# A change to a kernel

A Trainium2 kernel in raw Bass. Each change is traced through the code before it is run; then its result is given, and at the end why.

## The inputs

From the reference program:

~~~python
D_MODEL = 1024
BATCH = 1
SEQ = 256
DEPTH = 2
N_MIXERS = 2
N_RWKV_LAYERS = (DEPTH + 1) // 2
N_ATTN_LAYERS = DEPTH // 2
RMS_EPS = 1e-6
N_MOD = 6
RWKV_HEAD = 64
RWKV_HEADS = D_MODEL // RWKV_HEAD
D_DECAY_LORA = 64
D_AAA_LORA = 64
D_GATE_LORA = 128
RWKV_GN_EPS = 64e-5
N_DIRS = 2
N_SHIFT_MIX = 6
ATTN_GROUPS = ((128, 1), (512, 4), (2048, 16))
N_GROUPS = len(ATTN_GROUPS)
ATTN_HEADS = 8
ATTN_HEAD_DIM = D_MODEL // ATTN_HEADS
QKV_WIDTH = N_GROUPS * 3 * ATTN_HEADS * ATTN_HEAD_DIM
Q_BLOCK = 64
NEG_INF = -1e30
N_EXPERT_GROUPS = 4
EXPERTS_PER_GROUP = 8
TOP_K_INNER = 2
D_EXPERT = D_MODEL // 4
PLE_DIM = 256
HEAD_DIM = 64
DIFF_HEADS = 4
DSA_HEADS = 8
IDX_HEADS = 8
IDX_DIM = 64
TOPK_MAX = 256
N_GROUPS_2 = 4
TOP_K_IN_GROUP = 2
D_EXPERT_2 = 256
ROPE_THETA = 500000.0
ROT_DIM = HEAD_DIM // 4
Q_BLOCK_2 = 128
LN_EPS = 1e-5
NEG_INF_2 = -1e30
ALPHA = (2 * DEPTH) ** 0.25
BETA = (8 * DEPTH) ** -0.25
DIFF_WIDTH = DIFF_HEADS * 2 * HEAD_DIM
def setup_inputs(seed=0):
    out = dict(first_inputs(seed))
    for name, value in second_inputs(seed + 1).items():
        if name != "x":
            out[name + "_2"] = value
    return out
def setup_inputs(seed=0):
    import zlib
    import numpy as np
    out = dict(_drawn_inputs(seed))
    spreads = {}
    factors = {'norm_tm_g': 3.221,
     'rw_ln_w': 4.915,
     'rw_ln_b': 5.738,
     'moe_router_g_b': 4.126,
     'moe_router_e_b': 4.551,
     'diff_subln_g_2': 8.0,
     'ln1_g_2': 3.022,
     'ln1_b_2': 2.935,
     'b_route_group_2': 8.0,
     'b_route_expert_2': 6.328,
     'ln2_g_2': 3.303,
     'ln2_b_2': 3.112}
    for name, (base, spread) in spreads.items():
        noise = np.random.default_rng([zlib.crc32(name.encode()), seed]).standard_normal(out[name].shape)
        drawn = base * np.exp(spread * noise) if base else spread * noise
        out[name] = __import__('jax').numpy.asarray(drawn.astype(out[name].dtype))
    for name, factor in factors.items():
        out[name] = (out[name] * factor).astype(out[name].dtype)
    return out
~~~

## The kernel

This version passes the check below. Parts that the changes do not touch are left out, as marked.

~~~python
import math
from contextlib import ExitStack
import numpy as np
import concourse.bass as bass
from concourse import mybir
F32 = mybir.dt.float32
I32 = mybir.dt.int32
ALU = mybir.AluOpType
ACT = mybir.ActivationFunctionType
X = mybir.AxisListType.X
MUL, ADD, SUB, MAX = ALU.mult, ALU.add, ALU.subtract, ALU.max
P = 128
T, D = 256, 1024
TILES = T // P
K8 = D // P
DEPTH = 2
# ... lines 17 to 24 left out
HALF = 512
# ... lines 26 to 31 left out
EXPERTS = N_GROUPS * PER_GROUP
F = 256
ROUNDS, WIDE = 11, 4
CAP = P // WIDE
EX = (WIDE - 1) * ROUNDS
# ... lines 37 to 40 left out
W_IN_HALVES = [SEG["dq"], SEG["dk"], SEG["dv"], SEG["sq"], SEG["sk"], SEG["sv"]] + [SEG["ga"] + j * HALF for j in range(4)]
# ... lines 42 to 45 left out
ALPHA = (2 * DEPTH) ** 0.25
# ... lines 47 to 49 left out
        self.sem, self.base = sem, 0
# ... lines 51 to 54 left out
class Chain:
    def __init__(self, sem):
        self.sem, self.n = sem, 0
    def mark(self, ins):
        self.n += 1
        ins.then_inc(self.sem, 1)
    def link(self, eng, ins):
        self.mark(ins)
# ... lines 63 to 66 left out
    def take(self, n):
        assert self.at + n <= self.width, (self.at + n, self.width)
        v = self.buf[:, self.at:self.at + n]
        self.at += n
        return v
class Core:
    pass
def plan_streams(a):
# ... lines 75 to 80 left out
    def moe(layer, i, gate, up, down):
# ... lines 82 to 85 left out
        def first(q, ws=range(WIDE - 1)):
            for e, w in ((w * ROUNDS + q, w) for w in ws):
                if e < EXPERTS:
                    for half, v in enumerate((g, u)):
                        units.append(v[e])
                        tags.append((f"{'gu'[half]}{layer}", e))
                        places.append(("first", (WIDE - 1) * q + w, half))
        def second(q, ws=range(WIDE - 1)):
            for e, w in ((w * ROUNDS + q, w) for w in ws):
                if e < EXPERTS:
                    units.append(d[e])
                    tags.append((f"d{layer}", e))
                    places.append(("second", (WIDE - 1) * q + w, 0))
        first(0)
        first(1, (1, 2))
        second(1, (1, 2))
# ... lines 102 to 109 stand in the diff
    def conditions(i, spans):
        return jobs(a["ada_w"][i], [(j * D, D) for j in spans])
    def woven(name, main, i, places, each):
        side = conditions(i, LATER)
        units, tags = [], []
        for m, u in enumerate(main):
            units.append(u)
            tags.append((name, m))
# ... lines 118 to 123 left out
    for i in range(DEPTH):
# ... lines 125 to 139 left out
    for i in range(DEPTH):
        plan.append(("taken", SCRATCH))
        plan.append((f"win{i}", jobs(a["w_in_2"][i], [(SEG["iq"], SEG["ga"] - SEG["iq"])]) +
                     jobs(a["w_in_2"][i], [(c0, HALF) for c0 in W_IN_HALVES], per=4)))
# ... lines 144 to 149 left out
        units = moe(DEPTH + i, i, a["w_exp_gate_2"], a["w_exp_up_2"], a["w_exp_down_2"])
        plan += [(f"moe{DEPTH + i}", *(v[:6] for v in units)), ("hold", 0), (f"moe{DEPTH + i}", *(v[6:] for v in units))]
    return plan
def make_core(nc, ctx, a):
# ... lines 154 to 162 left out
    k.gate_row = sb("gate_rows", [P, 2, D])
# ... lines 164 to 169 left out
    k.ada_cols = sb("condition_columns", [P, DEPTH, 8, K8])
    k.desc = sb("descending", [P, PER_GROUP])
    k.places = sb("places", [P, PLACES])
    k.stat = sb("statistics", [P, 64])
    k.cos = sb("cos", [P, TILES, ROT // 2])
    k.sin = sb("sin", [P, TILES, ROT // 2])
    k.ps = ctx.enter_context(nc.psum_tensor("ps", [P, 8, HALF], F32))
# ... lines 177 to 179 left out
    k.used, k.used_second = sem("units_used"), sem("second_layers_used")
# ... lines 181 to 184 left out
        Signal(sem(n)) for n in ("small_landed", "early_landed", "router_landed", "stored"))
# ... lines 186 to 189 left out
        Signal(sem(n)) for n in ("ada_read", "ada_made", "ada_moved", "ada_rows", "lora_landed", "norm_ready", "ada_landed"))
# ... lines 191 to 193 left out
        Signal(sem(name)) for name in (
            "columns_moved", "rotated", "turned_in", "features_moved", "index_made", "index_moved", "units_scored",
            "units_scaled", "units_exp", "units_mixed", "units_turned", "units_moved", "units_valued", "units_out",
            "branch_ready"))
# ... lines 198 to 202 left out
    (k.slots_built, k.gated_built, k.taken, k.taken_act, k.taken_vec, k.turned, k.hidden_moved, k.gated_moved, k.silu_ready,
     k.hidden_ready, k.out_half, k.out_moved0, k.out_moved1) = (
        Signal(sem(name)) for name in (
            "slots_built", "gated_built", "tokens_taken", "taken_by_scalar", "taken_by_vector", "turned", "hidden_moved",
            "gated_moved", "silu_ready", "hidden_ready", "out_half", "out_moved0", "out_moved1"))
    (k.route_logits, k.route_turned, k.route_ranks, k.route_steps, k.route_exp, k.route_rows, k.route_constants,
     k.embed_turned, k.embed_ready, k.gates_ready) = (
        Signal(sem(name)) for name in (
            "route_logits", "route_turned", "route_ranks", "route_steps", "route_exponents", "route_rows", "route_constants",
            "embed_turned", "embed_ready", "gates_ready"))
    k.over_landed = [sem(f"overflow_landed{i}") for i in range(2 * DEPTH)]
    k.over_turn = [sem(f"overflow_turn{i}") for i in range(2 * DEPTH)]
# ... lines 215 to 222 left out
        Signal(sem(name)) for name in ("squares_ready", "bonus_ready", "variance_ready", "roots_ready",
                                       "output_ready"))
    k.plan, k.starts, k.stops, n = [], {}, [], 0
    k.slots, k.last, k.rounds, ring = [], [-1] * BESIDE.stop, [0] * BESIDE.stop, range(SLOTS)
    k.at, k.freed, k.turn = {}, [], {}
    for name, units, *tags in plan_streams(a):
# ... lines 229 to 242 left out
        def take(at, sem_, count):
            k.slots.append((at, k.last[at], k.rounds[at]))
            k.last[at] = len(k.slots) - 1
            k.rounds[at] += 1
            k.freed.append((sem_, count))
        if len(tags) == 2:
            layer = int(name[3:])
            if layer not in k.turn:
                age = lambda at: k.last[at]
                k.turn[layer] = (sorted(range(0, 8, 2), key=age) + [*BESIDE[0:4:2]],
                                 sorted(range(8, SLOTS), key=age) + [*BESIDE[4:]])
            for kind, m, half in tags[1]:
                if kind == "first":
                    take(k.turn[layer][0][m % 6] + half, k.used, start + 2 * m + half + 1)
                else:
                    take(k.turn[layer][1][m % 6], k.used_second, EXPERTS * layer + m + 1)
# ... lines 259 to 278 left out
def ahead(k, sp, end, most=None):
# ... lines 280 to 283 left out
    if most is not None:
# ... lines 285 to 299 left out
def project_tokens(k, pe, units, xT, rows, width, set_, per=2, ready=None, tile_done=None, tiles=(0, 1), release=None):
    halves = [(0, min(HALF, width))] + ([(HALF, width - HALF)] if width > HALF else [])
    for u in range(rows // per):
        landed(k, pe, units[u])
        if ready is not None:
            ready(u)
        w = unit(k, units[u], width, per)
        def product(kk, tile):
            s = per * u + kk
            for h, (c0, n) in enumerate(halves):
                mm = pe.matmul(k.ps[:, set_ * 4 + tile * 2 + h, 0:n], xT[:, s, tile * P:(tile + 1) * P],
                               w[:, kk, c0:c0 + n], start=(s == 0), stop=(s == rows - 1))
                if release is not None and (kk, tile, h) == (0, 0, 0) and release(u):
                    mm.then_inc(k.used, release(u))
            return mm
        if tile_done is None or u + 1 < rows // per:
# ... lines 316 to 325 left out
def project_features(k, pe, units, xT, rows, set_, ready=None, release=None):
    for u in range(rows // 2):
        landed(k, pe, units[u])
        if ready is not None:
            ready(u)
        w = unit(k, units[u], D)
        for kk in range(2):
            s = 2 * u + kk
            for m in range(K8):
# ... lines 335 to 337 left out
                if release is not None and (kk, m) == (0, 0) and release(u):
# ... lines 339 to 353 left out
        mm = pe.matmul(k.ps[:, bank_, m * K8 + s:m * K8 + s + 1], acc[:, s:D:K8], ones, start=True, stop=True)
    mm.then_inc(k.ada_made.sem, 1)
def condition_rows(k, pe, acc, bank_):
    ones = k.desc[:, PER_GROUP - 1:PER_GROUP].to_broadcast([P, P])
    for h in range(2):
        mm = pe.matmul(k.ps[:, bank_ + h, :], ones, acc[:, h * HALF:(h + 1) * HALF], start=True, stop=True)
    mm.then_inc(k.ada_made.sem, 1)
def condition_halves(k, pe, acc, bank_):
    ones = k.desc[:, PER_GROUP - 1:PER_GROUP].to_broadcast([P, 32])
    for h in range(2):
        mm = pe.matmul(k.ps[32 * h:32 * h + 32, bank_, :], ones, acc[:, h * HALF:(h + 1) * HALF], start=True, stop=True,
# ... lines 365 to 369 left out
def condition_out(k, link, vec, i, norm, bank_, m, spans):
    for n, j in enumerate(spans):
        src = k.mod[:, j, :] if bank_ is None else k.ps[:, bank_, (m + n) * K8:(m + n + 1) * K8]
# ... lines 373 to 376 left out
def load_gate_bias(k, eng, i, rows, landed_):
    for g in range(2):
        for h in range(2):
            c0, r = (3 * g + 2) * D + h * HALF, 32 * (2 * g + h)
            eng.dma_start(rows[r:r + 1, :], k.a["ada_b"][i:i + 1, c0:c0 + HALF]).then_inc(landed_.sem, 16)
def add_gate_bias(vec, link, acc, rows, g):
    for h in range(2):
        r, c = 32 * (2 * g + h), slice(h * HALF, (h + 1) * HALF)
# ... lines 385 to 408 left out
def opening_phase(k, b):
# ... lines 410 to 428 left out
    for i in range(DEPTH):
# ... lines 430 to 434 left out
    with k.nc.Block() as block:
# ... lines 436 to 442 left out
        def _(pool):
            link = lambda ins: k.pool_chain.link(pool, ins)
# ... lines 445 to 461 left out
        def _(pe):
# ... lines 463 to 469 left out
            for m in range(4, 8):
                landed(k, pe, n0 + m)
                w = unit(k, n0 + m, D)
                for kk in range(2):
                    s = 2 * (m - 4) + kk
                    for h in range(2):
                        r = 32 * (2 * kk + h)
                        mm = pe.matmul(k.ps[r:r + 32, 5, :], k.cond[:, s:s + 1].to_broadcast([P, 32]),
                                       w[:, kk, h * HALF:(h + 1) * HALF], start=(m == 4), stop=(m == 7),
# ... lines 479 to 483 left out
            for s in range(K8):
                for h in range(2):
                    mm = pe.matmul(k.ps[h * CH:(h + 1) * CH, 4, K8 + s:K8 + s + 1], accs[1][:, s:HALF:K8], pick[:, h:h + 1],
# ... lines 487 to 489 left out
        def _(vec):
            link = lambda ins: k.vec_chain.link(vec, ins)
# ... lines 492 to 527 left out
            link(vec.tensor_copy(accs[1][:, 0:HALF], k.ps[:, 5, :]))
# ... lines 529 to 544 left out
        def _(act):
            link = lambda ins: k.act_chain.link(act, ins)
# ... lines 547 to 589 left out
def to_features_phase(k, src, dst, rows, end, norm=None, loaded=0, first=None):
# ... lines 591 to 594 left out
    with k.nc.Block() as block:
# ... lines 596 to 599 left out
        def _(act):
            if norm is not None:
# ... lines 602 to 604 left out
            for s in range(shared, rows):
                t = k.ps[:, s // 2, (s % 2) * T:(s % 2 + 1) * T]
                if norm is None:
                    k.act_chain.mark(act.activation(dst[:, s, :], t, ACT.Copy))
# ... lines 609 to 613 left out
        def _(pe):
            if first is not None:
                condition_columns(k, pe, first[1], 4, 1)
            if norm is not None:
                keep_awake(k, pe, 6, 8 if first is not None else 19)
# ... lines 619 to 621 left out
            transposes(k, pe, src if norm is None else xn, rows, 0).then_inc(k.pe_done.sem, 1)
            if norm is not None:
                keep_awake(k, pe, 6, 7)
        @block.vector
        def _(vec):
            link = lambda ins: k.vec_chain.link(vec, ins)
            if norm is not None:
# ... lines 629 to 634 left out
                if first is not None:
# ... lines 636 to 643 left out
            for s in range(shared):
                t = k.ps[:, s // 2, (s % 2) * T:(s % 2 + 1) * T]
                if norm is None:
# ... lines 647 to 653 left out
    if first is not None:
        k.ada_made.close(2)
    if norm is not None:
        k.vec_done.close(2)
        k.act_done.close(1)
def residual_phase(k, name, xT, which, first=()):
    n0 = k.starts[name]
    with k.nc.Block() as block:
        @block.sync
        def _(sp):
            ahead(k, sp, n0 + 4 + 4 * len(first))
        @block.tensor
        def _(pe):
            project_tokens(k, pe, range(n0, n0 + 4), xT, K8, D, 0, tile_done=k.tile_done)
            if first:
                pe.wait_ge(k.used, n0 + 4)
            for m in range(4 * len(first)):
                pe.wait_ge(k.ada_read.sem, k.ada_read.at(m + 1))
                pe.sem_inc(k.used, 1)
                if m == 3:
                    condition_columns(k, pe, first[0], 4, 0)
                    keep_awake(k, pe, 6, 10)
            if not first:
                keep_awake(k, pe, 6, 11)
        @block.vector
        def _(vec):
            link = lambda ins: k.vec_chain.link(vec, ins)
            def conditions(units):
                for m in units if first else ():
# ... lines 683 to 695 left out
def v3(ap, a, n):
    return ap.rearrange("p (a n) -> p a n", a=a)
STAGES = tuple(2 ** s for s in range(1, int(math.log2(CH)) + 1))
FS = 256
# ... lines 700 to 752 left out
def rwkv_project_phase(k, b):
# ... lines 754 to 759 left out
    with k.nc.Block() as block:
# ... lines 761 to 768 left out
        def _(act):
# ... lines 770 to 772 left out
            for j, dst in enumerate((b.rT, b.kT, b.v)):
# ... lines 774 to 777 left out
                act.activation(dst, bank(k, 4 * (j % 2), 4).rearrange("p (t d) -> p t d", t=dst.shape[1]),
                               ACT.Copy).then_inc(k.act_done.sem, 1)
            act.wait_ge(k.ada_made.sem, k.ada_made.at(4))
            act.activation(k.gate_row[:, :, :], v3(bank(k, 4, 4), 2, D), ACT.Copy).then_inc(k.ada_moved.sem, 1)
# ... lines 782 to 784 left out
            act.activation(b.ta, k.ps[:, 1, 0:T], ACT.Copy).then_inc(k.act_done.sem, 1)
# ... lines 786 to 913 left out
def rwkv_jobs():
    place, made, moved, settled, turn = {}, [0, 0], [0, 0], {}, 0
# ... lines 916 to 934 left out
def rwkv_mix_phase(k, b):
# ... lines 936 to 956 left out
    extra = c.take(2 * TILES * FS)
# ... lines 958 to 998 left out
    with k.nc.Block() as block:
# ... lines 1000 to 1241 left out
        def _(act):
# ... lines 1243 to 1248 left out
            def move_bonus(n):
                job_made(act, "bonus", 0, n)
                act.activation(bonus[:, n % 3], job_bank("bonus", 0, n)[:, 0:16], ACT.Copy).then_inc(move_done("bonus", 0, n), 1)
# ... lines 1252 to 1258 left out
            def move_tokens(kind, z, n):
                job_made(act, kind, z, n)
                dst = {"at": aw[:, z, :, 0], "bt": lq[:, z, :, 2], "kt": ktok[:, z]}[kind]
                act.activation(dst.rearrange("p (q o) n -> p q o n", q=2),
                               job_bank(kind, z, n).rearrange("p (o q n) -> p q o n", q=2, n=CH),
                               ACT.Copy).then_inc(move_done(kind, z, n), 1)
            def move_inverse(z, n, i):
                products(act, z, n, at_inv(i))
                act.activation(inv[:, z].rearrange("p o n -> p (o n)"), k.ps[:, 4 * z + 1, :],
                               ACT.Copy).then_inc(k.inverse_ready[z].sem, 1)
# ... lines 1269 to 1271 left out
            def move_inverse_t(n, i):
                products(act, 1, n, at_invt(i))
                act.activation(invT[:, 1].rearrange("p o n -> p (o n)"), k.ps[:, 4, :],
                               ACT.Copy).then_inc(k.inverse_t_ready[1].sem, 1)
# ... lines 1276 to 1280 left out
            for n in range(NB):
# ... lines 1282 to 1318 left out
                for z in range(2):
                    products(act, z, n, MV)
                    act.activation(aw[:, z, :, 1], v3(k.ps[:, 4 * z + 2, :], 8, CH), ACT.Copy).then_inc(k.values_ready[z].sem, 1)
                for z in range(2):
                    products(act, z, n, W)
                    act.activation(wg[:, z, 4:8].rearrange("p o w n -> p (o w n)"), k.ps[:, 4 * z + 1, :],
                                   ACT.Copy).then_inc(k.solved_ready[z].sem, 1)
                for z in range(2):
# ... lines 1327 to 1330 left out
                    for par in range(2):
                        act.activation(y[:, z, par], k.ps[:, 4 * z + par, 0:256].rearrange("p (m t n) -> p m t n", m=2, t=TILES),
                                       ACT.Copy).then_inc(k.output_copied[z].sem, 1)
            finish_roots(NB - 1)
        @block.vector
        def _(vec):
            link = lambda ins: k.vec_chain.link(vec, ins)
# ... lines 1338 to 1386 left out
            def finish_squares(n):
                link(vec.tensor_tensor(extra, ysb, ysb, MUL))
            def finish_variances(n):
                link(vec.tensor_reduce(var, per_head(extra), X, ADD))
# ... lines 1391 to 1402 left out
            def finish_extra(n):
                job_moved(vec, "bonus", 0, n)
                for z in range(2):
                    mark(vec.tensor_tensor(extra.rearrange("p (z t h n) -> p z t h n", z=2, t=TILES, n=HN)[:, z],
# ... lines 1407 to 1410 left out
            def finish_sum(n):
                link(vec.tensor_tensor(ysb, ysb, extra, ADD))
            def finish_gates(n):
                for z in range(2):
                    job_made(vec, "gate", z, n)
                    vec.tensor_tensor(ysb[:, z * HALF:(z + 1) * HALF], ysb[:, z * HALF:(z + 1) * HALF], job_bank("gate", z, n),
# ... lines 1417 to 1545 left out
def router_loads(k, i):
# ... lines 1547 to 1550 left out
    if i < DEPTH:
# ... lines 1552 to 1557 left out
    else:
        j = i - DEPTH
# ... lines 1560 to 1564 left out
def load_router(k, eng, i):
    if i < 2 * DEPTH:
        for dst, src in router_loads(k, i):
            eng.dma_start(dst, src).then_inc(k.router_landed.sem, 16)
def route_parts(k, i, logits_at, ranks_at):
    a = k.a
    first = i < DEPTH
    NR = N_GROUPS + EXPERTS
    c = Carver(k.region, k.region_w)
    k.key, k.gate = (c.take(ROUNDS * TILES * WIDE).rearrange("p (q t w) -> p q t w", q=ROUNDS, t=TILES) for _ in range(2))
    k.over = v3(c.take(TILES * EXPERTS), EXPERTS, TILES)
    k.count = c.take(1).bitcast(I32)
    k.spare = v3(c.take(2 * ROUNDS), 2, ROUNDS).bitcast(I32)
    k.xm = c.take(TILES * D).rearrange("p (t s m) -> p t s m", t=TILES, s=K8)
    k.moe_end = c.at
    before, ones, weigh = (c.take(P) for _ in range(3))
# ... lines 1581 to 1584 left out
    largest, spare = c.take(ROUNDS), v3(c.take(2 * ROUNDS), 2, ROUNDS)
# ... lines 1586 to 1591 left out
    m0, mm, pg, m1, m2, ex, w1, w2 = (cols[:, j, :] for j in range(8))
# ... lines 1593 to 1614 left out
    def ranks(pe):
        pe.wait_ge(k.route_steps.sem, k.route_steps.at(3))
        pe.wait_ge(k.route_constants.sem, k.route_constants.at(1))
        if first:
# ... lines 1619 to 1624 left out
    def start_sums(pe):
        pe.wait_ge(k.route_steps.sem, k.route_steps.at(4))
        for b in range(4):
            pe.matmul(k.ps[:, b, :], k.ident[:, :] if first else weigh, k.x[:, b // 2, (b % 2) * HALF:(b % 2 + 1) * HALF],
                      start=True, stop=True)
    def copy_rows(act):
        for tile in range(TILES):
            k.act_chain.mark(act.activation(k.xm[:, tile], k.x[:, tile].rearrange("p (m s) -> p s m", s=K8), ACT.Copy))
        act.wait_ge(k.act_chain.sem, k.act_chain.n)
    def move_rows(act):
        act.wait_ge(k.route_turned.sem, k.route_turned.at(1))
        act.activation(k.xm.rearrange("p t s m -> p (t s m)"), bank(k, 4, 4), ACT.Copy).then_inc(k.route_rows.sem, 1)
# ... lines 1637 to 1641 left out
    def constants(pool):
        link = lambda ins: k.pool_chain.link(pool, ins)
        link(pool.memset(ones, 1.0))
        if not first:
# ... lines 1646 to 1653 left out
        link(pool.iota(order_.bitcast(I32), pattern=[[1, WIDE - 1], [0, ROUNDS]], base=0, channel_multiplier=0))
        for z in range(2):
            for w in range(WIDE - 1):
                for odd in range(2):
                    link(pool.memset(slots_of[:, z, w * ROUNDS + odd:(w + 1) * ROUNDS:2], float(k.turn[i][z][3 * odd + w])))
        pool.sem_inc(k.route_constants.sem, 1)
    def choose(vec):
        link = lambda ins: k.vec_chain.link(vec, ins)
# ... lines 1662 to 1681 left out
        link(vec.scalar_tensor_tensor(out=e2, in0=oh1, scalar=-BIG, in1=sel, op0=MUL, op1=ADD))
# ... lines 1683 to 1711 left out
        link(vec.scalar_tensor_tensor(out=above, in0=totals, scalar=float(WIDE), in1=order_, op0=MUL, op1=ADD))
        link(vec.tensor_reduce(largest, by_round(above), X, MAX))
        link(vec.tensor_tensor(by_round(pick), by_round(above),
                               largest.rearrange("p (q a) -> p q a", a=1).to_broadcast([P, ROUNDS, WIDE - 1]), ALU.is_equal))
# ... lines 1716 to 1722 left out
        link(vec.scalar_tensor_tensor(out=other, in0=other, scalar=float(CAP), in1=each(pick), op0=SUB, op1=MUL))
        link(vec.tensor_reduce(k.key[:, :, :, 0], by_round(other), X, ADD))
        link(vec.tensor_scalar(limit, pick, float(CAP), float(CAP), MUL, ADD))
# ... lines 1726 to 1731 left out
    def close():
# ... lines 1733 to 1735 left out
        if first:
# ... lines 1737 to 1822 left out
def experts_phase(k, i, extra=None):
    a = k.a
    j = i % DEPTH
    wg, wu, wd = ((a["moe_w_gate"], a["moe_w_up"], a["moe_w_down"]) if i < DEPTH else
                  (a["w_exp_gate_2"], a["w_exp_up_2"], a["w_exp_down_2"]))
    wg = wg[j].rearrange("g e (p k) f -> (g e) p (k f)", k=K8)
    wu = wu[j].rearrange("g e (p k) f -> (g e) p (k f)", k=K8)
    wd = wd[j].rearrange("g e (p r) n -> (g e) p (r n)", r=2)
# ... lines 1831 to 1839 stand in the diff
    c.at = KEPT
    over_w = v3(c.take(3 * SLOT), 3, SLOT)
    over_silu, over_hid, over_hidT = (v3(c.take(TILES * F), TILES, F) for _ in range(3))
    landed_, turn_ = k.over_landed[i], k.over_turn[i]
    OVER_STEPS = 7
    def experts_of(q):
        return [e for e in range(q, EXPERTS, ROUNDS)]
    def slot(kind, e, width=1):
# ... lines 1848 to 1854 left out
    seconds_used = lambda q: EXPERTS * i + min((WIDE - 1) * (q + 1), EXPERTS)
    def wait_pair(eng, sig, q):
        eng.wait_ge(sig.sem, sig.at(q + 1))
    def first_layer_done(eng, q):
        eng.wait_ge(k.used, firsts_used(q))
    def column(v, q):
        return v[:, q].rearrange("p t (w n) -> p t w n", n=1).to_broadcast([P, TILES, WIDE, CAP])
# ... lines 1862 to 1866 left out
    with k.nc.Block() as block:
# ... lines 1868 to 1878 left out
        def _(pe):
            def general(e):
# ... lines 1881 to 1894 left out
                mm.then_inc(turn_, 1)
                pe.wait_ge(turn_, OVER_STEPS * e + 7)
                w = v3(over_w[:, 2], 2, D)
                for r in range(2):
                    for tile in range(TILES):
                        for h in range(2):
                            mm = pe.matmul(k.ps[:, 2 * tile + h, :], over_hidT[:, r, tile * P:(tile + 1) * P],
                                           w[:, r, h * HALF:(h + 1) * HALF], start=False, stop=True, skip_group_check=True)
# ... lines 1903 to 1908 stand in the diff
                                       slots[:, tile].rearrange("p w n -> p (w n)"), start=(tile == 0), stop=(tile == 1))
                    if s % 4 == 3:
                        mm.then_inc(k.taken.sem, 1)
            def taken_out(q):
                wait_pair(pe, k.taken_act, q)
                wait_pair(pe, k.taken_vec, q)
            def turn(q, hidden, slots_):
                if hidden:
                    wait_pair(pe, k.hidden_ready, q)
                    for r in range(2):
                        mm = pe.transpose(k.ps[:, 7, r * P:(r + 1) * P], hid[:, r:F:2], k.ident[:, :])
                if slots_:
                    wait_pair(pe, k.gated_built, q + 1)
                    if q >= 0:
                        wait_pair(pe, k.gated_moved, q)
                    for tile in range(TILES):
                        mm = pe.transpose(k.ps[:, 7, T + tile * P:T + (tile + 1) * P],
                                          gated[:, tile].rearrange("p w n -> p (w n)"), k.ident[:, :])
                mm.then_inc(k.turned.sem, 1)
            numbered = k.store[:, 0:BESIDE.stop * SLOT].rearrange("p (m x) -> p m x", x=SLOT)
            spare = {}
            def first_layer(q):
                spare[q] = [pe.value_load(k.spare[0:1, z, q:q + 1], min_val=0, max_val=BESIDE.stop - 2 + z) for z in range(2)]
                taken_out(q)
                if q:
                    wait_pair(pe, k.hidden_ready, q - 1)
                wait_slots(pe, "gu", q)
                es = experts_of(q)
                for s in range(K8):
                    for w in range(WIDE):
                        both = (numbered[:, bass.ds(spare[q][0], 2)] if w == 0 else
                                v3(slot("g", es[min(w, len(es)) - 1], 2), 2, SLOT))
                        mm = pe.matmul(v3(k.ps[w * CAP:(w + 1) * CAP, 6, :], 2, F), xe[:, q % 2, s, w],
                                       both[:, :, s * F:(s + 1) * F], start=(s == 0), stop=(s == K8 - 1), skip_group_check=True)
                mm.then_inc(k.used, 2 * len(es))
            def second_layer(q):
                wait_pair(pe, k.hidden_moved, q)
# ... lines 1946 to 1952 stand in the diff
                    for r in range(2):
# ... lines 1954 to 1960 stand in the diff
                        mm.then_inc(k.out_half.sem, 1)
                mm.then_inc(k.used_second, len(es))
            def scatter(q):
# ... lines 1964 to 1984 stand in the diff
        def _(act):
            def general(e):
                act.wait_ge(turn_, OVER_STEPS * e + 2)
                act.activation(over_silu, v3(k.ps[:, 4, :], TILES, F), ACT.Silu).then_inc(turn_, 1)
# ... lines 1989 to 2003 stand in the diff
            def general(e):
                vec.wait_ge(turn_, OVER_STEPS * e + 3)
                vec.tensor_tensor(over_hid, v3(k.ps[:, 5, :], TILES, F), over_silu, MUL).then_inc(turn_, 1)
                vec.wait_ge(turn_, OVER_STEPS * e + 4)
                gate = k.over[:, bass.ds(e, 1)].rearrange("p a (t n) -> p (a t) n", n=1)
                if i < DEPTH:
                    down = v3(over_w[:, 2], 2, D)
                    vec.tensor_tensor(down, down, k.gate_row[:, 1:2, :].to_broadcast([P, 2, D]), MUL)
                vec.tensor_tensor(over_hid, over_hid, gate.to_broadcast([P, TILES, F]), MUL).then_inc(turn_, 1)
                vec.wait_ge(turn_, OVER_STEPS * e + 6)
                vec.tensor_copy(over_hidT, v3(k.ps[:, 6, :], 2, T)).then_inc(turn_, 1)
                vec.wait_ge(turn_, OVER_STEPS * e + 8)
            def build(q):
                ids = k.places[:, 0:CAP].rearrange("p (a b n) -> p a b n", a=1, b=1).to_broadcast([P, TILES, WIDE, CAP])
                if q:
                    wait_pair(vec, k.turned, q - 1)
                vec.tensor_tensor(slots, ids, column(k.key, q), ALU.is_equal).then_inc(k.slots_built.sem, 1)
                wait_pair(vec, k.slots_built, q)
# ... lines 2022 to 2031 stand in the diff
            build(1)
            for q in range(ROUNDS):
                wait_pair(vec, k.silu_ready, q)
# ... lines 2035 to 2055 stand in the diff
    for sig in (k.slots_built, k.gated_built, k.hidden_moved, k.gated_moved,
                k.silu_ready, k.hidden_ready, k.out_half, k.out_moved0, k.out_moved1):
        sig.close(ROUNDS)
    k.taken.close(2 * ROUNDS)
    k.taken_act.close(ROUNDS)
    k.taken_vec.close(ROUNDS)
    k.turned.close(ROUNDS + 1)
def moe_sums_phase(k):
    with k.nc.Block() as block:
# ... lines 2065 to 2068 left out
        def _(act):
            k.act_chain.link(act, act.activation(k.x[:, 1], bank(k, 2, 2), ACT.Copy))
def qkv_phase(k, b):
    qkv, ada = ([k.at[name, m] for m in range(n)] for name, n in (("qkv", 36), ("ada1", 16)))
    accs = (k.gate_row[:, 0], k.gate_row[:, 1]) * 2
# ... lines 2074 to 2078 left out
    gate_bias = c.take(HALF)
# ... lines 2080 to 2083 left out
    halves = m.take(HALF)
    apart = b.away[:, len(GROUPS) - 1]
    with k.nc.Block() as block:
# ... lines 2087 to 2093 left out
        def _(vec):
            link = lambda ins: k.vec_chain.link(vec, ins)
# ... lines 2096 to 2116 left out
            for step, m in enumerate(COLUMNS + ROWS):
# ... lines 2118 to 2125 left out
                else:
                    link(vec.tensor_copy(k.gate_row[:, step - 2], bank(k, 0 if step == 2 else 4, 2)))
# ... lines 2128 to 2158 left out
        def _(act):
            load_gate_bias(k, act, 1, gate_bias, k.lora_landed)
            for n, (g, j) in enumerate(jobs):
# ... lines 2162 to 2164 left out
                act.activation(dst, v3(src, dst.shape[1], dst.shape[2]), ACT.Copy,
# ... lines 2166 to 2174 left out
def dilated_phase(k, b):
# ... lines 2176 to 2186 left out
    with k.nc.Block() as block:
        @block.tensor
        def _(pe):
# ... lines 2190 to 2195 left out
            def turned(h):
# ... lines 2197 to 2219 left out
            for h in range(AH):
                turned(h)
# ... lines 2222 to 2226 left out
        def _(act):
# ... lines 2228 to 2234 left out
            for h in range(AH):
                if h:
                    act.wait_ge(k.values_made.sem, k.values_made.at(h))
                for tile in range(TILES):
                    act.wait_ge(k.probs_turned[tile].sem, k.probs_turned[tile].at(h + 1))
                    k.act_chain.mark(act.activation(pT[:, 0:2, tile], v3(bank(k, 5 + tile), 2, T), ACT.Copy))
                k.act_chain.link(act, act.activation(pT[:, 2], v3(bank(k, 7), TILES, T), ACT.Copy))
# ... lines 2242 to 2245 left out
        def _(vec):
            link = lambda ins: k.vec_chain.link(vec, ins)
# ... lines 2248 to 2274 left out
def norm_columns(k, i):
    a = k.a
    return {DEPTH - 1: (a["final_g"],), DEPTH: (a["ln2_g_2"][0], a["ln2_b_2"][0])}.get(i, ())
# ... lines 2278 to 2290 left out
def move_normed_act(k, act, n, bank0):
    act.wait_ge(k.columns_landed.sem, k.columns_landed.at(16 * n))
    act.wait_ge(k.pe_done.sem, k.pe_done.at(1))
    for s in range(K8 // 2, K8):
        t = k.ps[:, bank0 + s // 2, (s % 2) * T:(s % 2 + 1) * T]
        if n == 2:
            ins = act.activation(k.xT[:, s, :], t, ACT.Identity, scale=k.scale_col[:, 0, s:s + 1], bias=k.scale_col[:, 1, s:s + 1])
        else:
            ins = act.activation(k.xT[:, s, :], t, ACT.Copy, scale=k.scale_col[:, 0, s:s + 1])
        k.act_chain.mark(ins)
    act.wait_ge(k.act_chain.sem, k.act_chain.n)
def move_normed_vec(k, vec, n, bank0):
    vec.wait_ge(k.columns_landed.sem, k.columns_landed.at(16 * n))
    vec.wait_ge(k.pe_done.sem, k.pe_done.at(1))
    for s in range(K8 // 2):
        t = k.ps[:, bank0 + s // 2, (s % 2) * T:(s % 2 + 1) * T]
        if n == 2:
            ins = vec.tensor_scalar(k.xT[:, s, :], t, k.scale_col[:, 0, s:s + 1], k.scale_col[:, 1, s:s + 1], MUL, ADD)
        else:
            ins = vec.tensor_scalar(k.xT[:, s, :], t, k.scale_col[:, 0, s:s + 1], None, MUL)
        k.vec_chain.mark(ins)
    vec.wait_ge(k.vec_chain.sem, k.vec_chain.n)
def rms_rows_phase(k, gain):
# ... lines 2314 to 2316 left out
    with k.nc.Block() as block:
# ... lines 2318 to 2324 left out
        def _(act):
            act.dma_start(k.gate_row[:, 0], gain.partition_broadcast(P)).then_inc(k.rows_landed.sem, 16)
# ... lines 2327 to 2329 left out
            act.activation(k.x[:, 1], k.x[:, 1], ACT.Copy, scale=ss[:, 1:2]).then_inc(k.act_done.sem, 2)
            move_normed_act(k, act, 1, 4)
        @block.vector
        def _(vec):
            link = lambda ins: k.vec_chain.link(vec, ins)
# ... lines 2335 to 2348 left out
def layer_norm_phase(k, gain, bias, n_used, product=None, embed=None, at=0, features=False):
# ... lines 2350 to 2352 left out
    if features:
        row, off = k.gate_row[:, 0], k.gate_row[:, 1]
    plain = product is not None or features
    mean, var, minus = k.stat[:, 0:TILES], k.stat[:, TILES:2 * TILES], k.stat[:, 2 * TILES:2 * TILES + 1]
    def sums(tile):
        return bank(k, 2 * tile, 2) if product is None else k.x[:, tile]
    with k.nc.Block() as block:
        @block.sync
        def _(sp):
            ahead(k, sp, n_used if embed is None else embed.end)
        @block.tensor
        def _(pe):
            if product is not None:
# ... lines 2366 to 2369 left out
        def _(act):
            link = lambda ins: k.act_chain.link(act, ins)
            act.dma_start(row, gain.partition_broadcast(P)).then_inc(k.rows_landed.sem, 16)
            act.dma_start(off, bias.partition_broadcast(P)).then_inc(k.rows_landed.sem, 16)
            if product is not None:
                load_columns(k, act, (gain, bias))
            if embed is not None:
                embed.load(act)
            if product is None:
# ... lines 2379 to 2381 left out
            link(act.activation(sq1, sums(1), ACT.Copy, accum_out=minus))
            link(act.activation(minus, minus, ACT.Copy, scale=-1.0 / D))
# ... lines 2384 to 2387 left out
            if plain:
                act.wait_ge(k.vec_done.sem, k.vec_done.at(3))
                act.activation(k.x[:, 1], k.x[:, 1], ACT.Copy, scale=var[:, 1:2]).then_inc(k.act_done.sem, 1)
# ... lines 2391 to 2393 left out
        def _(vec):
            link = lambda ins: k.vec_chain.link(vec, ins)
            mark = k.vec_chain.mark
            for tile in reversed(range(TILES)):
                if tile == 0 or product is None:
# ... lines 2399 to 2401 left out
                if product is not None and tile == 1:
# ... lines 2403 to 2405 left out
            if product is not None:
# ... lines 2407 to 2433 left out
    if product is not None:
# ... lines 2435 to 2453 left out
def second_front_phase(k, b, i):
# ... lines 2455 to 2479 left out
    def score(tile, w=None):
        c0 = T if tile == 0 else 0
        return k.ps[:, 4:6, c0:c0 + keys(tile)] if w is None else k.ps[:, 4 + w, c0:c0 + keys(tile)]
    def weights(tile):
        return v3(k.ps[:, 7 - tile, 0:2 * keys(tile)], 2, keys(tile))
    with k.nc.Block() as block:
# ... lines 2486 to 2497 left out
        def _(pe):
            def quarter(q):
                j, c = q // 4, q % 4
                per, width = (2, SEG["ga"] - SEG["iq"]) if j == 0 else (4, HALF)
# ... lines 2502 to 2506 left out
                for kk in range(2):
                    s_ = 2 * c + kk
                    row = w[:, s_ % per]
                    for tile in range(TILES):
                        x = k.xT[:, s_, tile * P:(tile + 1) * P]
                        mm = pe.matmul(k.ps[:, 2 * (j % 2) + tile, :], x, row[:, 0:HALF], start=(s_ == 0), stop=(s_ == K8 - 1))
                        if j == 0:
                            mm = pe.matmul(k.ps[:, 4, tile * P:tile * P + width - HALF], x, row[:, HALF:width],
# ... lines 2515 to 2526 left out
            def index_scores(tile):
# ... lines 2528 to 2530 left out
                for hd in range(SH):
# ... lines 2532 to 2534 left out
                    mm = pe.matmul(k.ps[:, 4 + (1 + tile) * par + at // HALF, at % HALF:at % HALF + keys(tile)],
# ... lines 2536 to 2609 left out
        def _(act):
# ... lines 2611 to 2613 left out
            def columns_out(j):
                used_up(k, act, n0 + 4 + 2 * j)
                src = k.ps[:, 2 * (j % 2):2 * (j % 2) + 2, :]
                if j == 0:
                    k.act_chain.mark(act.activation(b.h[:, :, SEG["iq"]:SEG["iq"] + HALF], src, ACT.Copy))
                    n = SEG["ga"] - SEG["iq"] - HALF
                    k.act_chain.link(act, act.activation(b.h[:, :, SEG["iq"] + HALF:SEG["ga"]],
                                                         v3(k.ps[:, 4, 0:TILES * P], TILES, P)[:, :, 0:n], ACT.Copy))
# ... lines 2622 to 2624 left out
                if c0 < SEG["ga"]:
                    ins = act.activation(b.h[:, :, c0:c0 + HALF], src, ACT.Copy)
                else:
                    g, c0 = divmod(c0 - SEG["ga"], D)
                    ins = act.activation(b.sg[:, g, :, c0:c0 + HALF], src, ACT.Sigmoid)
                ins.then_inc(k.columns_moved.sem, 1)
            def features_out(count, bank0, slot0, slots):
                for g in range(0, slots, 2):
                    n = min(2, slots - g)
                    act.wait_ge(k.turned_in.sem, k.turned_in.at(count + g // 2 + 1))
                    act.activation(b.f[:, slot0 + g:slot0 + g + n], v3(k.ps[:, bank0 + g // 2, 0:n * T], n, T),
                                   ACT.Copy).then_inc(k.features_moved.sem, 1)
# ... lines 2637 to 2682 left out
        def _(vec):
# ... lines 2684 to 2736 left out
            def unit_out(u):
                vec.wait_ge(k.units_valued.sem, k.units_valued.at(u + 1))
                src = v3(k.ps[:, 7, T:2 * T], TILES, P)
                if u < DH:
                    ins = vec.tensor_copy(b.ya[:, :, u * P:(u + 1) * P], src)
                else:
                    dst = b.yb[:, :, (u - DH) * P:(u - DH + 1) * P]
                    ins = vec.tensor_tensor(dst.rearrange("p t (w n) -> p t w n", w=2),
# ... lines 2745 to 2747 left out
                ins.then_inc(k.units_out.sem, 1)
# ... lines 2749 to 2836 left out
def second_layer_phases(k, i):
# ... lines 2838 to 2871 left out
    def load(act):
        act.dma_start(p_tok, a["p_2"][i, 0].rearrange("(t p) d -> p t d", p=P)).then_inc(k.early_landed.sem, 16)
        act.wait_ge(k.embed_turned.sem, k.embed_turned.at(1))
        act.activation(pT, v3(k.ps[:, 4, :], 2, T), ACT.Copy).then_inc(k.embed_ready.sem, 1)
# ... lines 2876 to 2954 left out
~~~

## The check

Each version is built for the chip and then run in the instruction-level simulator with its race detector on. The run must end, and the outputs must be finite and agree with the reference within bounds. A version can fail by a data race, a semaphore race, a deadlock, NaN or inf, wrong values, a read of memory that it has not written, or a refusal by the build. The simulator fills memory that was never written with NaN and refuses most reads of bytes that still belong to an earlier tile.

## Change 1, to the kernel above

~~~diff
--- before.py
+++ after.py
@@ -102,8 +102,10 @@
         first(1, (0,))
         second(0)
         second(1, (0,))
+        first(2)
         for q in range(2, ROUNDS):
-            first(q)
+            if q + 1 < ROUNDS:
+                first(q + 1)
             second(q)
         assert len(units) == 3 * EXPERTS
         return units, tags, places
@@ -1831,9 +1833,9 @@
     n0 = k.starts[f"moe{i}"]
     c = Carver(k.region, k.region_w, k.moe_end)
     slots, gated = (c.take(TILES * P).rearrange("p (t w n) -> p t w n", t=TILES, w=WIDE) for _ in range(2))
-    gatedT = v3(c.take(2 * T), 2, T)
+    gatedT = v3(c.take(3 * T), 3, T)
     silu_out, hid = c.take(F), c.take(F)
-    hidT = v3(c.take(2 * P), 2, P)
+    hidT = c.take(2 * 2 * P).rearrange("p (b r n) -> p b r n", b=2, r=2)
     out = c.take(D)
     xe = c.take(2 * K8 * P).rearrange("p (b s w n) -> p b s w n", b=2, s=K8, w=WIDE)
     assert c.at <= KEPT
@@ -1903,6 +1905,9 @@
                 mm.then_inc(turn_, 1)
             def take_tokens(q):
                 wait_pair(pe, k.slots_built, q)
+                if q > 2:
+                    wait_pair(pe, k.out_moved0, q - 3)
+                    wait_pair(pe, k.out_moved1, q - 3)
                 for s in range(K8):
                     for tile in range(TILES):
                         mm = pe.matmul(k.ps[:, 4 + s // 4, (s % 4) * P:(s % 4 + 1) * P], k.xm[:, tile, s],
@@ -1946,7 +1951,7 @@
                 if q:
                     wait_pair(pe, k.out_moved0, q - 1)
                     wait_pair(pe, k.out_moved1, q - 1)
-                taken_out(min(q + 1, ROUNDS - 1))
+                taken_out(min(q + 2, ROUNDS - 1))
                 wait_slots(pe, "d", q)
                 es = experts_of(q)
                 for h in range(2):
@@ -1954,7 +1959,7 @@
                         for w in range(WIDE):
                             both = (numbered[:, bass.ds(spare[q][1], 1)].rearrange("p a (z x) -> p (a z) x", z=2) if w == 0 else
                                     v3(slot("d", es[min(w, len(es)) - 1]), 2, D))
-                            mm = pe.matmul(k.ps[w * CAP:(w + 1) * CAP, 4 + h, :], hidT[:, r, w * CAP:(w + 1) * CAP],
+                            mm = pe.matmul(k.ps[w * CAP:(w + 1) * CAP, 4 + h, :], hidT[:, q % 2, r, w * CAP:(w + 1) * CAP],
                                            both[:, r, h * HALF:(h + 1) * HALF], start=(r == 0), stop=(r == 1),
                                            skip_group_check=True)
                     if h == 0:
@@ -1964,21 +1969,28 @@
                 for h, moved in enumerate((k.out_moved0, k.out_moved1)):
                     wait_pair(pe, moved, q)
                     for tile in range(TILES):
-                        pe.matmul(k.ps[:, 2 * tile + h, :], gatedT[:, q % 2, tile * P:(tile + 1) * P],
+                        pe.matmul(k.ps[:, 2 * tile + h, :], gatedT[:, q % 3, tile * P:(tile + 1) * P],
                                   out[:, h * HALF:(h + 1) * HALF], start=False, stop=True, skip_group_check=True)
             take_tokens(0)
             turn(-1, False, True)
-            for q in range(ROUNDS):
+            for q in range(ROUNDS - 1):
                 first_layer(q)
-                if q + 1 < ROUNDS:
-                    take_tokens(q + 1)
-                turn(q, True, q + 1 < ROUNDS)
-                second_layer(q)
-                scatter(q)
-                if q == 1 and extra is not None:
+                take_tokens(q + 1)
+                turn(q, True, True)
+                if q:
+                    second_layer(q - 1)
+                    scatter(q - 1)
+                if q == 2 and extra is not None:
                     for b in range(4):
                         pe.matmul(k.ps[:, b, :], k.ident[:, :], extra[:, b // 2, (b % 2) * HALF:(b % 2 + 1) * HALF],
                                   start=False, stop=True, skip_group_check=True)
+            q = ROUNDS - 1
+            first_layer(q)
+            second_layer(q - 1)
+            turn(q, True, False)
+            scatter(q - 1)
+            second_layer(q)
+            scatter(q)
             overflow(pe, general)
             pe.transpose(k.ps[:, 7, 0:P], k.ident[:, :], k.ident[:, :]).then_inc(k.used, EXPERTS)
         @block.scalar
@@ -1989,15 +2001,19 @@
             def take_tokens(q):
                 act.wait_ge(k.taken.sem, k.taken.at(2 * q + 1))
                 act.activation(xe[:, q % 2, 0:4].rearrange("p s w n -> p (s w n)"), k.ps[:, 4, :], ACT.Copy).then_inc(k.taken_act.sem, 1)
+            def move_out(q):
+                if i >= DEPTH:
+                    wait_pair(act, k.out_half, q)
+                    act.activation(out[:, 0:HALF], k.ps[:, 4, :], ACT.Copy).then_inc(k.out_moved0.sem, 1)
             take_tokens(0)
             for q in range(ROUNDS):
                 first_layer_done(act, q)
                 act.activation(silu_out, k.ps[:, 6, 0:F], ACT.Silu).then_inc(k.silu_ready.sem, 1)
                 if q + 1 < ROUNDS:
                     take_tokens(q + 1)
-                if i >= DEPTH:
-                    wait_pair(act, k.out_half, q)
-                    act.activation(out[:, 0:HALF], k.ps[:, 4, :], ACT.Copy).then_inc(k.out_moved0.sem, 1)
+                if q:
+                    move_out(q - 1)
+            move_out(ROUNDS - 1)
             overflow(act, general)
         @block.vector
         def _(vec):
@@ -2022,10 +2038,23 @@
                 vec.tensor_tensor(gated, slots, column(k.gate, q), MUL).then_inc(k.gated_built.sem, 1)
             def move_gated(q):
                 wait_pair(vec, k.turned, q)
-                vec.tensor_copy(gatedT[:, q % 2], k.ps[:, 7, T:2 * T]).then_inc(k.gated_moved.sem, 1)
+                vec.tensor_copy(gatedT[:, q % 3], k.ps[:, 7, T:2 * T]).then_inc(k.gated_moved.sem, 1)
             def take_tokens(q):
                 vec.wait_ge(k.taken.sem, k.taken.at(2 * q + 2))
                 vec.tensor_copy(xe[:, q % 2, 4:8].rearrange("p s w n -> p (s w n)"), k.ps[:, 5, :]).then_inc(k.taken_vec.sem, 1)
+            def move_hidden(q):
+                wait_pair(vec, k.turned, q + 1)
+                vec.tensor_copy(hidT[:, q % 2].rearrange("p r n -> p (r n)"), k.ps[:, 7, 0:T]).then_inc(k.hidden_moved.sem, 1)
+            def move_out(q):
+                if i < DEPTH:
+                    wait_pair(vec, k.out_half, q)
+                    vec.tensor_tensor(out[:, 0:HALF], k.ps[:, 4, :], k.gate_row[:, 1, 0:HALF], MUL).then_inc(k.out_moved0.sem, 1)
+                vec.wait_ge(k.used_second, seconds_used(q))
+                if i < DEPTH:
+                    ins = vec.tensor_tensor(out[:, HALF:D], k.ps[:, 5, :], k.gate_row[:, 1, HALF:D], MUL)
+                else:
+                    ins = vec.tensor_copy(out[:, HALF:D], k.ps[:, 5, :])
+                ins.then_inc(k.out_moved1.sem, 1)
             build(0)
             take_tokens(0)
             move_gated(0)
@@ -2035,21 +2064,14 @@
                 vec.tensor_tensor(hid, k.ps[:, 6, F:2 * F], silu_out, MUL).then_inc(k.hidden_ready.sem, 1)
                 if q + 1 < ROUNDS:
                     take_tokens(q + 1)
-                wait_pair(vec, k.turned, q + 1)
-                vec.tensor_copy(hidT.rearrange("p r n -> p (r n)"), k.ps[:, 7, 0:T]).then_inc(k.hidden_moved.sem, 1)
-                if q + 1 < ROUNDS:
+                    move_hidden(q)
                     move_gated(q + 1)
                 if q + 2 < ROUNDS:
                     build(q + 2)
-                if i < DEPTH:
-                    wait_pair(vec, k.out_half, q)
-                    vec.tensor_tensor(out[:, 0:HALF], k.ps[:, 4, :], k.gate_row[:, 1, 0:HALF], MUL).then_inc(k.out_moved0.sem, 1)
-                vec.wait_ge(k.used_second, seconds_used(q))
-                if i < DEPTH:
-                    ins = vec.tensor_tensor(out[:, HALF:D], k.ps[:, 5, :], k.gate_row[:, 1, HALF:D], MUL)
-                else:
-                    ins = vec.tensor_copy(out[:, HALF:D], k.ps[:, 5, :])
-                ins.then_inc(k.out_moved1.sem, 1)
+                if q:
+                    move_out(q - 1)
+            move_hidden(ROUNDS - 1)
+            move_out(ROUNDS - 1)
             vec.sem_inc(turn_, 1)
             overflow(vec, general)
             used_up(k, vec, n0 + 3 * EXPERTS)
~~~

### Trace

1. Hunks in order.
- Stream plan: `first(2)` is queued before the loop, then `first(q + 1)` goes before `second(q)`.
- Carver: `gatedT` goes from 2 to 3 buffers of 256 words and `hidT` from one to two of 256 words.
- PE `take_tokens`: waits on `out_moved0/1` of q-3 when q > 2; banks 4 and 5.
- `second_layer`: `taken_out(min(q + 2, 10))`, reads `hidT[:, q % 2]`.
- `scatter`: `gatedT[:, q % 3]`. The PE loop runs second_layer and scatter one round late, with a separate tail. `extra` moves to q == 2.
- ACT: `move_out(q - 1)` follows `take_tokens(q + 1)`.
- Vector: `move_hidden` and `move_out` become functions, and `move_out` is delayed by one round.

2. Is the stream complete? The unchanged head holds first 0, first 1, second 0 and second 1 (6+6+3+3 = 18 units). Then come first(2), and for q=2..10 first(3)..first(10) with second(2)..second(10). Nothing is duplicated, so `assert len(units) == 3 * EXPERTS` gives 96. The `v[:6]` / `v[6:]` split still cuts after first(0). Splits for layers below DEPTH are in lines left out.

3. Can the loader stall in a cycle? First-layer pairs use `m % 6`, so round q+1 reuses the slots of q-1, freed by `used` at `start + 2*m + half + 1`. The PE adds `2 * len(es)` in first_layer(q-1). second(q) reuses q-2's slots, freed by second_layer(q-2), now run in loop q-1. In the queue first(q+2) stands behind second(q), so first_layer(q+2) needs second_layer(q-2), three loops earlier. Example: first(4) is behind first(3) [first_layer(1)] and second(2) [second_layer(0), loop 1]; it is needed in loop 4. No cycle. Slot choice by round parity (`3*odd+w`) is the same as before.

4. Space: growth is 256+256 words, 2 KiB per partition. From `c.at` = 0 the printed takes give 176+64+1+22+2048 = 2311, then 512+768+512+512+1024+2048, total 7687 words, if the carver starts at zero. `assert c.at <= KEPT` guards the overlap with `over_w`, but KEPT is in a line left out, so this cannot be decided.

5. PE first trips. Loop 0: first_layer(0), take 1, turn 0. Loop 1: first_layer(1), take 2, turn 1, second 0, scatter 0. Loop 2: first 2, take 3, turn 2, second 1, scatter 1, extra. Is anything overwritten in banks 4/5? take(3) follows second 0, and its added wait is `out_moved` of 0. take(2) has no prior second layer, and `taken_out(1)` in first_layer(1) cleared take(1). second_layer(0) waits `taken_out(2)`, and take(2) is the latest write there. Middle, loop 5: take(6) waits out_moved(3), and second_layer(4) waits taken_out(6) and out_moved(3). These match.

6. `hidT`: move_hidden(5) writes buffer 1 after `turned` of turn(5); the last reader of buffer 1 is second_layer(3), in loop 4, before turn(5) on the PE. MATMULs complete in program order, per the Trainium skill's TensorE page, so turn(5)'s increment covers it. In the tail, turn(10) follows second_layer(9), while buffer 0's reader is second_layer(8) in loop 9. Clear. The read side waits `hidden_moved`.

7. `gatedT`: move_gated(6) in vector iteration 5 writes slot 0, last held by 3. scatter(3) is in PE loop 4, ahead of turn(5), which that copy awaits. With two buffers slot 0 would still hold round 4, unscattered; three suffice.

8. Bank 7: second_layer(q-1)'s `hidden_moved` wait no longer precedes turn(q). Could turn(5) overwrite columns 0:T while move_hidden(4) reads? turn(5) first waits `hidden_ready` of 5, set by the vector op after move_hidden(4), move_gated(5) and build(6) in queue order. The skill's TensorE page calls VectorE strict FIFO, and its VectorE page says the next op does not start until the pipe empties, except that a next op that is not held starts earlier, and that this is not a visibility fence. Here the hazard is a read followed by another engine's write, with a full iteration's ops and waits on `slots_built` (build(6) waits on its own product) between them. The printed `general` likewise publishes `down` through the next vector op's `turn_`, so this inference is used elsewhere. Closed; the gated half also waits `gated_moved`.

9. `hid`, `silu_out` and bank 6: `hid` for round q is written after move_hidden(q-1) has waited for turn(q-1), its reader. silu(q) writes after first_layer(q), which waits `hidden_ready` q-1. Bank 6 has the same guard, and the vector reads its upper half only after `silu_ready`.

10. `out` has a single buffer. move_out(q) writes the first half after `out_half` of q, issued after scatter(q-1) on the PE. The other half follows `used_second`, min(3(q+1),32), e.g. 18 for q=5. In the tail, scatter(9) precedes second_layer(10). second_layer(q) waits both moves of q-1 before reusing banks 4/5.

11. `xe` is double buffered: take(q+1) fills the parity of q-1, read by first_layer(q-1), which precedes the `taken` increment on the PE. Nothing changed.

12. Deadlock over the three queues, loop q. take(q+1) needs build(q+1), done in vector iteration q-1 before move_out(q-2), and out_moved(q-2), from second_layer(q-2) in loop q-1. turn(q) needs hidden_ready(q), i.e. silu(q), behind only move_out(q-2) on ACT. second_layer(q-1) needs hidden_moved(q-1) and taken_out(q+1), both before move_out(q-1) on their queues. All point backwards.

13. Tail. Vector iteration 10 does hid(10), then move_out(9), which needs second_layer(9). The PE issues first(10), second(9) [hidden_moved(9) in iteration 9, `taken_out(10)`], then turn(10), which needs hidden_ready(10), already ahead of move_out(9). scatter(9), move_hidden(10), second(10), move_out(10), scatter(10) follow. It ends.

14. Counts: `turned` gets turns -1..10, 12 = ROUNDS + 1. `hidden_moved`, `out_moved0`, `out_moved1` and `out_half` reach 11; `gated_moved` gets 0..10, 11. Each `close` agrees.

15. `spare`: the second value for q-1 is read after the pair for q is loaded. It is kept in a dict per round with separate `value_load` results, so values are not renamed. Register allocation is not printed; three live values is modest. scatter(10) has no own `gated_moved` wait, but move_gated(10) precedes move_hidden(10), whose signal second_layer(10) awaits.

16. `extra` adds with `start=False` into banks 0-3 after scatter(1), as before, so the sums differ at most in position. Before `overflow`, `vec.sem_inc(turn_, 1)` still follows move_out(10), and scatter(10) waits on both moves.

17. Weighing: no ordering, value or progress fault found. The riskiest new access is turn(q)'s write to bank 7 against move_hidden(q-1), closed by `wait_pair(pe, k.hidden_ready, q)`. What remains open is KEPT and the hidden stream slicing. The forecast is a pass.

Verdict before the run: it passes the check (chance of passing: 86 in 100).

### Result

The version passed the check. It also gave the right result on a Trainium2 chip.

## Why change 1 passed

A near version produced NaN or inf:

~~~text
NonfiniteError: statistics has 11 nonfinite elements, 4.296875%
~~~

From that version to this one:

~~~diff
--- before.py
+++ after.py
@@ -2039,5 +2039,5 @@
             def move_gated(q):
                 wait_pair(vec, k.turned, q)
-                vec.tensor_copy(gatedT[:, q % 2], k.ps[:, 7, T:2 * T]).then_inc(k.gated_moved.sem, 1)
+                vec.tensor_copy(gatedT[:, q % 3], k.ps[:, 7, T:2 * T]).then_inc(k.gated_moved.sem, 1)
             def take_tokens(q):
                 vec.wait_ge(k.taken.sem, k.taken.at(2 * q + 2))
~~~

The change runs `scatter(q - 1)` after `turn(q, True, True)`, so the gate matrix of one round must outlive the arrival of later ones. The sizes and indices that keep this right are `gatedT = v3(c.take(3 * T), 3, T)`, the reader `gatedT[:, q % 3, ...]` and the writer `vec.tensor_copy(gatedT[:, q % 3], ...)`. The copy of round 6 goes to slot 0 and waits for turn(5). On the tensor queue scatter(3), the previous user of slot 0, stands before that turn.

The near version differs only in the writer, which used `q % 2`. Slot 2 is then never written in this phase, yet scatter(2) reads it as a matmul operand. scatter(3) reads slot 0, where round 4 has replaced round 2, while round 3 was written to slot 1. The sums in banks 0 to 3 take in these values, and the message reports 11 nonfinite elements in `statistics`. 11 is 4.296875% of 256, which fits a P by TILES view. Why only 11 are nonfinite is not shown; likely slot 2 holds bytes left by earlier phases in `k.region` rather than all NaN.

The rule comes from the code: writer and reader of a rotating buffer must use the same modulus, and every slot read must have been written. The pass, in the simulator and on the chip, is reported for the matched indices.

The trace in hindsight. Step 7 decided it: it traced slot 0 from round 3 to round 6 with the writer at modulus 3, and its remark that two buffers would clobber round 4 holds on recount. 

Step 1 left out the writer's `q % 3`, the very line of the near version. Step 8 leaned on queue order, and rightly: the `gated_moved` wait in `turn` stands after the transposes that write columns 0:T, so it guards only the gated half. The hidden half rests on `hidden_ready` and the order of the vector queue. Step 10 gave 18 without the `EXPERTS * i` base, so it fits layer 0 only.

Steps 2, 4 and 15 rested partly on left-out lines or an assumption: the other splits, KEPT, register allocation. The pass settles that the build accepts them. 7687 words, 96 units, 12 turns and 11 moves all recount correctly.

To carry over. When a software pipeline is deepened by one round and a rotating buffer gains a slot, check that every writer and every reader changed to the same modulus, then trace one slot from its last reader to its next write.
